# A change to a kernel

A Trainium2 kernel in raw Bass. Each change is traced through the code before it is run; then its result is given, and at the end why.

## The inputs

From the reference program:

~~~python
D_MODEL = 2048
BATCH = 1
SEQ = 512
DEPTH = 1
HEAD_DIM = 128
MIX_W = D_MODEL
RET_HEADS = (MIX_W // 2) // HEAD_DIM
RET_W = RET_HEADS * HEAD_DIM
RET_CHUNK = 128
DSA_HEADS = (MIX_W // 2) // HEAD_DIM
DSA_KV_HEADS = 2
DSA_W = DSA_HEADS * HEAD_DIM
DSA_KV_W = DSA_KV_HEADS * HEAD_DIM
IDX_HEADS = 16
IDX_DIM = 64
TOPK_MAX = 256
Q_BLOCK = 128
D_FF = 4 * D_MODEL
N_MOD = 6
IN_SPLITS = (RET_W, RET_W, RET_W, RET_W,
             DSA_W, DSA_KV_W, DSA_KV_W,
             IDX_HEADS * IDX_DIM, IDX_DIM, IDX_HEADS)
IN_WIDTH = sum(IN_SPLITS)
EPS = 1e-6
kernel_name = "hybrid_retention_dsa_adaln_block"
_drawn_inputs = setup_inputs
def setup_inputs(seed: int = 0) -> dict:
    key = jax.random.key(seed)
    ks = jax.random.split(key, 16)
    nrm = jax.random.normal
    f32 = jnp.float32
    return {
        "x": nrm(ks[0], (BATCH, SEQ, D_MODEL), f32),
        "c": nrm(ks[1], (BATCH, D_MODEL), f32),
        "w_ada": nrm(ks[2], (DEPTH, D_MODEL, N_MOD * D_MODEL), f32) * (0.5 * D_MODEL ** -0.5),
        "b_ada": nrm(ks[3], (DEPTH, N_MOD * D_MODEL), f32) * 0.01,
        "norm1_g": 1.0 + 0.02 * nrm(ks[4], (DEPTH, D_MODEL), f32),
        "norm2_g": 1.0 + 0.02 * nrm(ks[5], (DEPTH, D_MODEL), f32),
        "w_in": nrm(ks[6], (DEPTH, D_MODEL, IN_WIDTH), f32) * (D_MODEL ** -0.5),
        "ret_beta": 1.0 + 0.02 * nrm(ks[7], (DEPTH, RET_W), f32),
        "q_norm_g": 1.0 + 0.02 * nrm(ks[8], (DEPTH, HEAD_DIM), f32),
        "k_norm_g": 1.0 + 0.02 * nrm(ks[9], (DEPTH, HEAD_DIM), f32),
        "idx_k_norm_g": 1.0 + 0.02 * nrm(ks[10], (DEPTH, IDX_DIM), f32),
        "dsa_beta": 1.0 + 0.02 * nrm(ks[11], (DEPTH, DSA_W), f32),
        "w_out": nrm(ks[12], (DEPTH, MIX_W, D_MODEL), f32) * (MIX_W ** -0.5),
        "w_mlp1": nrm(ks[13], (DEPTH, D_MODEL, D_FF), f32) * (D_MODEL ** -0.5),
        "w_mlp2": nrm(ks[14], (DEPTH, D_FF, D_MODEL), f32) * (D_FF ** -0.5),
    }
def setup_inputs(seed=0):
    import zlib
    import numpy as np
    out = dict(_drawn_inputs(seed))
    spreads = {}
    factors = {'b_ada': 3.281,
     'norm1_g': 8.0,
     'norm2_g': 21.226,
     'ret_beta': 36.558,
     'q_norm_g': 8.0,
     'k_norm_g': 8.0,
     'idx_k_norm_g': 8.0,
     'dsa_beta': 25.912}
    for name, (base, spread) in spreads.items():
        noise = np.random.default_rng([zlib.crc32(name.encode()), seed]).standard_normal(out[name].shape)
        drawn = base * np.exp(spread * noise) if base else spread * noise
        out[name] = __import__('jax').numpy.asarray(drawn.astype(out[name].dtype))
    for name, factor in factors.items():
        out[name] = (out[name] * factor).astype(out[name].dtype)
    return out
~~~

## The kernel

This version passes the check below. Parts that the changes do not touch are left out, as marked.

~~~python
import math
import numpy as np
import concourse.bass as bass
from concourse import mybir
F32 = mybir.dt.float32
F32R = mybir.dt.float32r
ALU = mybir.AluOpType
ACT = mybir.ActivationFunctionType
P = 128
L = 512
D = 2048
NB = L // P
KT = D // P
FF = 4 * D
HEADS = 8
KV = 2
PER_KV = HEADS // KV
HW = HEADS * P
IDX_HEADS, IDX_DIM = 16, 64
# ... lines 20 to 28 left out
SMALL = IDX_DIM + IDX_HEADS
HI, LO = 0, 1
PASSES = ((HI, HI), (HI, LO), (LO, HI))
V_C, V_N1, V_N2, V_RB, V_DB, V_QG, V_KG, V_IG, V_ROWS = 0, 16, 32, 48, 56, 64, 65, 66, 67
C_ID, C_CAUSAL, C_NEG, C_ONES, C_COS, C_SIN, C_QDEC, C_KDEC, C_END = (
    0, 128, 256, 384, 512, 768, 1024, 1056, 1088)
U_SMALL, U_IQ, U_LOOP, PER_G = 4, 5, 7, 10
IQ_EARLY = 3
EARLY = 4 * P + IQ_EARLY * P
LATE = P + SMALL
IQ_ORDER = (0, 1, 2, 7, 3, 4, 5, 6)
Q_SMALL, Q_IQ = 4 * U_SMALL, 4 * U_IQ
U_WO = U_LOOP + KV * PER_G
U_MLP = U_WO + 8
# ... lines 43 to 45 left out
Q_LOOP, Q_WO, Q_MLP = 4 * U_LOOP, 4 * U_WO, 4 * U_MLP
# ... lines 47 to 52 left out
ROUNDS = (2, 2, 2, 2, 3, 4, 3, 3, 2, 3, 3, 3, 3, 3, 3, 3, 4)
Q_INDEX = 24
INDEX_ITEMS = (6, 6, 6, 6, 4, 4, 4, 4, 4, 4)
# ... lines 56 to 62 stand in the diff
Q_HEAD = max(ADA_SUM_AT) + 2
ADA_EARLY = [n for n in range(ADA_PIECES) if n % 2 and ADA_AT[n] < Q_LOOP + Q_TURN_AT - 1]
ADA_LATE = [n for n in range(ADA_PIECES) if n % 2 and Q_LOOP + Q_TURN_AT - 1 <= ADA_AT[n] < Q_LOOP + PER_GQ + 23]
# ... lines 66 to 69 left out
class Steps:
    def __init__(self, eng, sem):
        self.eng, self.sem, self.n = eng, sem, 0
    def step(self, ins):
        ins.then_inc(self.sem, 1)
        self.n += 1
    def link(self, ins):
        self.step(ins)
        self.eng.wait_ge(self.sem, self.n)
    def wait(self):
        self.eng.wait_ge(self.sem, self.n)
def build(nc, x, vecs, b_ada, consts, w_ada, w_in, w_out, w_mlp1, w_mlp2, out):
    base = 16512
    def at(name, offset, shape, dt=F32):
        return nc.alloc_sbuf_tensor_at(name, shape, dt, offset=base + offset)
    h = at("h", 0, [P, KT, 2, L], F32R)
    raw = at("raw", 65536, [P, 2, 4096])
    w_hi = at("w_hi", 98304, [P, 4, 1024], F32R)
    w_lo = at("w_lo", 114688, [P, 4, 1024], F32R)
# ... lines 89 to 95 left out
    RB = XR + 32768
    con = at("con", RB, [P, C_END])
# ... lines 98 to 114 left out
    w_idx = small("w_idx", NB, IDX_HEADS)
    q_gain = small("q_gain", 8)
    RC = RB + 4352 + 2048
    part_rows = at("part_rows", RC, [P, L])
    ada_acc = [part_rows, at("ada_acc1", RC + 2048, [P, L])]
    ada_rows = [at("ada_rows0", RC + 4096, [P, 4, 512]), at("ada_rows1", XR + 24576, [P, 4, 512]),
                at("ada_rows2", XR + 8192, [P, 4, 512])]
    score = at("score", RC + 12288, [P, 1280])
    pT = at("pT", RC + 12288, [P, 1280])
    masks = at("masks", RC + 17408, [P, 1280])
    nat = at("nat", RC + 22528, [P, NB, L])
    prob = at("prob", RC + 22528, [P, 1280])
    k_nat = at("k_nat", RC + 22528, [P, NB, KV * P])
# ... lines 128 to 133 stand in the diff
    rot = at("rot", RC + 34816, [P, 2, 256])
    junk = at("junk", RC + 34816, [P, L])
    shift_part = at("shift_part", RC + 34816, [P, L])
    c_wide = at("c_wide", RC + 2048, [P, KT, 32])
    stage = at("stage", RC + 36864, [P, 2, L])
    tmp1 = at("tmp1", RC + 36864, [P, 2, L])
    diag1 = at("diag1", RC + 36864, [P, NB, P])
# ... lines 141 to 149 stand in the diff
    ss = at("ss", RC, [P, L])
    diag2 = at("diag2", RC + 2048, [P, NB, P])
    mid = at("mid", RC, [P, 8, 2, L], F32R)
    relu = at("relu", RC + 32768, [P, 2, L])
    out_nat = at("out_nat", RC + 32768, [P, 2, L])
    sq = at("sq", RC + 36864, [P, 2, L])
    pj = nc.alloc_psum_tensor("pj", [P, 4, L], F32)
    pa = nc.alloc_psum_tensor("pa", [P, 4, L], F32)
    xT_dram = nc.dram_tensor("xT_dram", (P, KT, L), F32).ap()
    ret_dram = nc.dram_tensor("ret_dram", (4, L, HW), F32).ap()
    ident, causal = con[:, C_ID:C_ID + P], con[:, C_CAUSAL:C_CAUSAL + P]
    neg, ones = con[:, C_NEG:C_NEG + P], con[:, C_ONES:C_ONES + P]
    sem = nc.alloc_semaphore
# ... lines 163 to 169 left out
    v_taken, nat_stored = sem("v_taken"), sem("nat_stored")
    ret_landed = [sem(f"ret_landed{i}") for i in range(3)]
    out_stored = [sem("out_stored0"), sem("out_stored1")]
    hi_done, lo_done, chunk_used = sem("hi_done"), sem("lo_done"), sem("chunk_used")
    proj_done, proj_free = sem("proj_done"), sem("proj_free")
# ... lines 175 to 179 left out
    ms_ready, rstd_ready = sem("ms_ready"), sem("rstd_ready")
    c_wide_ready = sem("c_wide_ready")
    first_used, first_taken = sem("first_used"), sem("first_taken")
# ... lines 183 to 188 stand in the diff
    idx_added = sem("idx_added")
    q_squared, q_turned, qT_ready = sem("q_squared"), sem("q_turned"), sem("qT_ready")
    rg_exp, stage_ready = sem("rg_exp"), sem("stage_ready")
    logits_done, logits_ready = sem("logits_done"), sem("logits_ready")
# ... lines 193 to 252 left out
    def items_at(q):
        m = q - Q_INDEX
        return range(sum(INDEX_ITEMS[:m]), sum(INDEX_ITEMS[:m + 1])) if 0 <= m < len(INDEX_ITEMS) else ()
# ... lines 256 to 267 left out
    ADA_AFTER, after = {}, 0
    for n in range(2, ADA_PIECES):
        after = max(after, ada_place(n)[2] - 1)
        ADA_AFTER.setdefault(after, []).append(n)
    block = nc.Block()
    with block:
        @block.sync
        def _(sp):
            def ada_piece(n):
                (sec, k), (b, _, freed) = divmod(n, 4), ada_place(n)
                if n == 0:
                    sp.wait_ge(first_used, 32)
                if n == ADA_EARLY[0]:
                    sp.wait_ge(xT_stored, 16)
                    sp.wait_ge(t_ready, KT)
                if n == ADA_LATE[0]:
                    sp.wait_ge(idx_done, len(ITEMS))
                need(sp, ada_added, freed)
                col = 2 * D + 512 * sec
                sp.dma_start(ada_rows[b][:], ada_v[:, 4 * k:4 * k + 4, col:col + 512]).then_inc(ada_landed[b], 16)
            def store(g, gr, tb):
                use = 8 * g + 4 * (gr - GR_RQ) + tb
                sp.wait_ge(stage_ready, use + 1)
                sp.dma_start(ret_dram[gr - 1, P * tb:P * tb + P, 512 * g:512 * g + 512],
                             stage[:, use % 2, :]).then_inc(ret_stored[use % 2], 16)
            def store_nat(kind, g, taken, count):
                sp.wait_ge(taken, count)
                sp.dma_start(ret_dram[kind, :, 512 * g:512 * g + 512].rearrange("(b p) n -> p b n", p=P),
                             nat[:]).then_inc(nat_stored, 16)
            def load_head(k):
                g = k // 4
                if k == 0:
                    sp.wait_ge(mod_taken, 8 + ADA_SUMS)
                elif k == 1:
                    sp.wait_ge(y_ready, HEADS)
                elif k == 2:
                    sp.wait_ge(nat_stored, 64)
                else:
                    sp.wait_ge(z_ready, k - 2)
                for s in range(2):
# ... lines 308 to 314 stand in the diff
                    g, r = divmod(q - Q_LOOP, PER_GQ)
                    if r == 15:
                        store_nat(0, g, proj_free, 8 + 16 * g + 8)
# ... lines 318 to 329 left out
            def after_unit(u):
                if u == U_WO - 1:
                    load_head(2)
                    sp.wait_ge(yd_ready, HEADS)
                    sp.wait_ge(xT_stored, 16)
                    sp.dma_start(resid[:], xT_dram).then_inc(resid_landed, 16)
                for k in {U_WO: (3,), U_WO + 1: (4, 5), U_WO + 2: (6, 7)}.get(u, ()):
                    load_head(k)
            def load_unit(u):
# ... lines 339 to 341 left out
                sp.dma_start(dst, unit_source(u)).then_inc(raw_landed[u % 2], 16)
# ... lines 343 to 348 left out
            sp.dma_start(con[:], consts).then_inc(const_landed, 16)
            for s in range(2):
                sp.dma_start(x_nat[:, s, :], x[P * s:P * s + P, :]).then_inc(x_landed[s], 16)
            for t in range(4):
                first_piece(0, t)
            for s in range(2):
                sp.wait_ge(x_turned, 4 * s + 4)
                sp.wait_ge(x_squared, s + 1)
                sp.dma_start(x_nat[:, s, :], x[P * (s + 2):P * (s + 3), :]).then_inc(x_landed[s], 16)
# ... lines 358 to 360 left out
            for cc in range(1, 4):
                for t in range(8):
                    if t == 4:
                        if cc == 1:
                            sp.wait_ge(x_turned, 16)
                            sp.wait_ge(x_squared, 4)
# ... lines 367 to 370 left out
            sp.wait_ge(x_taken, 16)
            sp.dma_start(xT_dram, resid[:]).then_inc(xT_stored, 16)
# ... lines 373 to 378 left out
            with sp.Fori(0, STEPS) as c:
                for m in range(PER_C):
                    u = U_MLP + m
                    sp.wait_ge(lo_done, 4 * (u - 1) + 4 * PER_C * c)
                    if m < 4:
                        a, hf = divmod(m, 2)
# ... lines 385 to 390 left out
        def _(act):
            def split_hi(u, j, trip=0):
# ... lines 393 to 395 left out
                act.activation(split_chunk(w_hi, u, j), raw_chunk(u, j), ACT.Copy).then_inc(hi_done, 1)
            def take_first(cc, sec):
                act.wait_ge(first_used, 8 * cc + 4 * sec + 4)
                need(act, mod_summed, cc)
                act.activation((shift_part if sec else part_rows)[:], pa[:, 3, :], ACT.Copy).then_inc(first_taken, 1)
# ... lines 401 to 404 left out
            def softmax_exp(hd):
                act.wait_ge(logits_ready, hd + 1)
# ... lines 407 to 411 left out
            def take_pT(hd):
                for kb in TURN_ORDER:
                    (bank, col), width = TURN_AT[kb], L - P * kb
                    act.wait_ge(p_turned, 3 * hd + bank + 1)
                    act.activation(pT[:, PT_AT[kb]:PT_AT[kb] + width], pa[:, bank, col:col + width],
                                   ACT.Copy).then_inc(pT_ready, 1)
            def take_iq(tile, place, bank, q):
                act.wait_ge(chunk_used, q + 1)
# ... lines 420 to 422 left out
                act.activation(iqT[:, tile, :], bank, ACT.Copy).then_inc(iq_ready, 1)
            def take_group(g, group, done):
                for tb in range(NB):
                    if tb < 3:
                        act.wait_ge(proj_done, 3 * (1 + group + 5 * g) + tb + 1)
                    else:
                        act.wait_ge(chunk_used, Q_LOOP + PER_GQ * g + 8 * group + 8)
# ... lines 430 to 436 left out
                    act.activation(nat[:, tb, :], pj[:, tb, :], ACT.Copy).then_inc(done, 1)
            def square_q(g, tb):
                if tb == 0 and g > 0:
                    act.wait_ge(logits_ready, PER_KV * g)
                act.wait_ge(proj_free, 8 + 16 * g + tb + 1)
# ... lines 442 to 445 left out
            def take_qT(g):
                if g == 0:
                    act.wait_ge(ada_added, ADA_EARLY[-1] + 1)
                for j in range(PER_KV):
                    act.wait_ge(q_turned, 4 * g + j + 1)
                    act.activation(qT[:, j, :], pa[:, j, :], ACT.Copy, scale=q_gain[:, 0:1]).then_inc(qT_ready, 1)
            def before_split(q):
                if Q_LOOP <= q < Q_WO:
                    g, r = divmod(q - Q_LOOP, PER_GQ)
                    if r in (7, 15):
                        take_group(g, r // 8, proj_free)
                    if r == 39:
                        take_group(g, 4, v_taken)
# ... lines 459 to 465 stand in the diff
                act.wait_ge(idx_done, n + 1)
                need(act, idx_added, n - 1)
                act.activation(stage[:, n % 2, 0:span(i)], pa[:, n % 4, 0:span(i)], ACT.Relu).then_inc(idx_taken, 1)
            def slot(q):
                if q == Q_SMALL - 1:
                    for t in range(IQ_EARLY):
# ... lines 472 to 477 stand in the diff
                for n in items_at(q + 1):
                    index_relu(n)
                if Q_LOOP <= q < Q_WO:
# ... lines 481 to 489 left out
                if q == Q_WO - 3:
                    act.wait_ge(chunk_used, Q_WO - 4)
                    act.wait_ge(y_ready, HEADS)
                    for t in range(HEADS):
                        act.activation(h[:, t, HI, :], y_raw[:, t, :], ACT.Copy).then_inc(yd_hi, 1)
                if q == Q_WO - 1:
# ... lines 496 to 503 stand in the diff
                        act.activation(qkT[:, b, :], pa[:, b, :], ACT.Copy).then_inc(qkT_ready, 1)
                if Q_WO + 3 <= q < Q_WO + 16 and q % 2:
                    retention_hi((q - Q_WO - 3) // 2)
                if q == Q_WO + 15:
                    retention_hi(7)
            def retention_hi(k):
                act.wait_ge(z_turned, k + 1)
                act.activation(h[:, 8 + k, HI, :], pa[:, 0, :], ACT.Copy,
# ... lines 512 to 514 left out
            for tb in range(NB):
                if tb == 1:
                    act.wait_ge(rows_taken, 2)
                    act.activation(csilu[:, 1, :], vec[:, V_C:V_C + KT], ACT.Exp, scale=-1.0).then_inc(silu_exp, 1)
# ... lines 519 to 524 left out
                for q in range(4):
                    act.wait_ge(x_turned, 4 * tb + q + 1)
                    act.activation(resid[:, 4 * q:4 * q + 4, P * tb:P * tb + P],
                                   pj[:, q, :].rearrange("p (k t) -> p k t", k=4), ACT.Copy).then_inc(x_taken, 1)
# ... lines 529 to 551 left out
            def relu_tile(n, c):
                a, j = divmod(n, 4)
                act.wait_ge(chunk_used, 4 * (U_MLP + 2 * a + 1) + j + 1 + 32 * c)
# ... lines 555 to 558 left out
                act.activation(relu[:, n % 2, :], (pa if a else pj)[:, j, :], ACT.Relu).then_inc(relu_done, 1)
            def mid_high(n, c):
                act.wait_ge(sq_ready, 8 * c + n + 1)
                act.activation(mid[:, n, HI, :], sq[:, n % 2, :], ACT.Copy).then_inc(mid_hi, 1)
# ... lines 563 to 629 left out
        def _(dve):
# ... lines 631 to 642 left out
            dve.tensor_tensor(csilu[:, 0, :], csilu[:, 1, :], vec[:, V_C:V_C + KT], ALU.mult).then_inc(silu_ready, 1)
# ... lines 644 to 657 left out
            def spread(stat, diag, ready_count):
                dve.wait_ge(rstd_ready, ready_count)
                for tb in range(NB):
                    dve.tensor_scalar(diag[:, tb, :], ident, stat[:, tb:tb + 1], None, ALU.mult).then_inc(diag_ready, 1)
# ... lines 662 to 665 left out
            def modulate(kt, which, src, rstd, tmp, shift_col, ready, hi_sem, done, go):
                if go == 0:
                    need(dve, done, kt - 1)
                    dve.scalar_tensor_tensor(tmp[:, kt % 2, :], src[:, kt, :], gain[:, which, kt:kt + 1], rstd,
                                             ALU.mult, ALU.mult).then_inc(ready, 1)
                else:
                    dve.wait_ge(hi_sem, kt + 1)
                    dve.scalar_tensor_tensor(h[:, kt, LO, :], tmp[:, kt % 2, :], mod[:, shift_col + kt:shift_col + kt + 1],
                                             h[:, kt, HI, :].bitcast(F32), ALU.add, ALU.subtract).then_inc(done, 1)
            for cc in range(4):
                if cc == 0:
                    dve.wait_ge(x_squared, NB)
                    dve.tensor_scalar(ms[:, 0:NB], ms[:, 0:NB], 1.0 / D, EPS, ALU.mult, ALU.add).then_inc(ms_ready, 1)
# ... lines 679 to 691 left out
            def bank_ready(u_last, ni, b):
                if b < 3:
                    dve.wait_ge(proj_done, 3 * ni + b + 1)
                else:
                    dve.wait_ge(chunk_used, 4 * u_last + 4)
            def mean_square(src, n, width):
                places = L // width
                for i in range(n):
                    if i % places == 0:
                        own.wait()
                    at_ = width * (i % places)
                    own.step(dve.tensor_tensor_reduce(junk[:, at_:at_ + width], src(i), src(i), 1.0, 0.0, ALU.mult, ALU.add,
                                                      ms[:, i:i + 1]))
# ... lines 705 to 715 stand in the diff
            def scale_small():
                dve.wait_ge(rstd_ready, 3)
                for tb in range(NB):
                    for twice in range(2):
                        dve.tensor_scalar(ik2[:, tb, twice, :], ik_nat[:, tb, :], ms[:, tb:tb + 1], None,
                                          ALU.mult).then_inc(ik_ready, 1)
            def take_kv():
                dve.wait_ge(xT_stored, 16)
                for tb in range(NB):
                    bank_ready(U_SMALL - 1, 0, tb)
                    own.step(dve.tensor_copy(k_nat[:, tb, :], pj[:, tb, 0:KV * P]))
                    dve.tensor_copy(v_nat[:, tb, :], pj[:, tb, KV * P:]).then_inc(proj_free, 1)
                own.wait()
                mean_square(lambda i: k_nat[:, i // 2, P * (i % 2):P * (i % 2) + P], 8, P)
            def scale_k():
                dve.wait_ge(rstd_ready, 2)
                for i in range(8):
                    k_i = k_nat[:, i // 2, P * (i % 2):P * (i % 2) + P]
                    dve.tensor_scalar(k_i, k_i, ms[:, i:i + 1], None, ALU.mult).then_inc(k_ready, 1)
            def take_kT():
                for g in range(KV):
                    dve.wait_ge(k_turned, g + 1)
                    dve.tensor_scalar(kT[:, g, :], pa[:, 1 + g, :], vec[:, V_KG:V_KG + 1], None,
                                      ALU.mult).then_inc(kT_ready, 1)
            def take_ikT():
                dve.wait_ge(ik_turned, 1)
                dve.tensor_scalar(ikT[:], pa[:, 0, :], vec[:, V_IG:V_IG + 1], None, ALU.mult).then_inc(ikT_ready, 1)
            def index_item(n):
# ... lines 744 to 747 left out
                if hh == 0:
                    dve.tensor_scalar(dst, src, w_col, None, ALU.mult).then_inc(idx_added, 1)
                else:
                    dve.wait_ge(idx_added, n)
                    dve.scalar_tensor_tensor(dst, src, w_col, dst, ALU.mult, ALU.add).then_inc(idx_added, 1)
# ... lines 753 to 763 left out
            def mean_q(g):
                dve.wait_ge(q_squared, 16 * g + 16)
                dve.tensor_scalar(ms[:], ms[:], 1.0 / P, EPS, ALU.mult, ALU.add).then_inc(ms_ready, 1)
            def take_rotated(g, gr):
                dec = C_QDEC if gr == GR_RQ else C_KDEC
                for tb in range(NB):
# ... lines 770 to 779 left out
                    own.step(dve.tensor_tensor(s3[:, :, :, 1], x3[:, :, :, 0], sin, ALU.mult))
                    own.step(dve.tensor_tensor(r0, x3[:, :, :, 1], sin, ALU.mult))
                    dve.tensor_tensor(r1, x3[:, :, :, 1], cos, ALU.mult).then_inc(proj_free, 1)
                    own.wait()
                    own.step(dve.tensor_tensor(s3[:, :, :, 0], s3[:, :, :, 0], r0, ALU.subtract))
                    dve.wait_ge(proj_free, 8 + 16 * g + 4 * gr + tb + 1)
                    own.link(dve.tensor_tensor(s3[:, :, :, 1], s3[:, :, :, 1], r1, ALU.add))
                    sh = stage[:, use % 2, :].rearrange("p (h d) -> p h d", h=4)
# ... lines 788 to 793 stand in the diff
                    own.step(dve.tensor_tensor_reduce(
                        prob[:, MASK_AT[i]:MASK_AT[i] + span(i)], pa[:, bank, col:col + span(i)],
                        masks[:, MASK_AT[i]:MASK_AT[i] + span(i)], 1.0, -3.0e38, ALU.add, ALU.max, mx[:, i:i + 1]))
                own.wait()
                g, j = divmod(hd, PER_KV)
                dve.wait_ge(rstd_ready, 4 + g)
                dve.scalar_tensor_tensor(mx[:, 4:8], mx[:, 0:4], -1.0, q_rstd(j), ALU.mult,
                                         ALU.mult).then_inc(logits_ready, 1)
            def normalise(hd):
                dve.wait_ge(exp_done, 4 * hd + 4)
                own.link(dve.reciprocal(sums[:, 4:8], sums[:, 0:4]))
                for i in range(NB):
                    p_i = prob[:, MASK_AT[i]:MASK_AT[i] + span(i)]
                    dve.tensor_scalar(p_i, p_i, sums[:, 4 + i:5 + i], None, ALU.mult).then_inc(p_ready, 1)
            def take_y(hd):
                dve.wait_ge(pv_done, hd + 1)
                dve.tensor_scalar(y_raw[:, hd, :], pa[:, 3, :], vec[:, V_DB + hd:V_DB + hd + 1], None,
                                  ALU.mult).then_inc(y_ready, 1)
# ... lines 812 to 828 left out
            for q in range(Q_WO):
# ... lines 830 to 832 left out
                    take_kv()
                if q == Q_SMALL + 1:
# ... lines 835 to 841 stand in the diff
                if q == Q_IQ + 2:
                    take_ikT()
                for n in items_at(q):
# ... lines 845 to 872 left out
            def add_out(v, last):
                t = v % KT
                dve.wait_ge(chunk_used, 4 * U_WO + v + 1)
# ... lines 876 to 879 left out
                dve.scalar_tensor_tensor(resid[:, t, :], pj[:, t % 4, :], mod[:, 2 * KT + t:2 * KT + t + 1],
                                         resid[:, t, :], ALU.mult, ALU.add).then_inc(added, 1)
                if last:
# ... lines 883 to 891 left out
                    else:
                        dve.tensor_tensor(sq[:, 1, :], resid[:, t, :], resid[:, t, :], ALU.mult).then_inc(ss_ready, 1)
# ... lines 894 to 898 left out
            def ret_inner(k):
                dve.wait_ge(inner_done, k + 1)
                dve.tensor_tensor(innerT[:].rearrange("p (n c) -> p n c", n=NB),
                                  pa[:, 3, :].rearrange("p (n c) -> p n c", n=NB),
                                  causal.unsqueeze(1).to_broadcast([P, NB, P]), ALU.mult).then_inc(inner_ready, 1)
            def ret_norm(k):
# ... lines 905 to 913 left out
                for n in range(NB):
                    own.step(dve.tensor_scalar(z[:, n, :], pa[:, 3, P * n:P * n + P], bn2[:, n, 0:1], ms[:, n:n + 1],
                                               ALU.subtract, ALU.mult))
                own.wait()
                dve.tensor_tensor(z[:], z[:], gate_e[k % 2][:].rearrange("p (b d) -> p b d", b=NB),
                                  ALU.mult).then_inc(z_ready, 1)
            def silu_gate(k):
                e = gate_e[k % 2][:]
# ... lines 922 to 928 stand in the diff
                                         h[:, 8 + k, HI, :].bitcast(F32), ALU.mult, ALU.subtract).then_inc(yr_ready, 1)
            silu_gate(0)
# ... lines 931 to 949 left out
            dve.tensor_scalar(ms[:, 0:NB], pa[:, 2, 0:NB], 1.0 / D, EPS, ALU.mult, ALU.add).then_inc(ms_ready, 1)
# ... lines 951 to 957 left out
            def mlp_step(c, last):
                for n in range(9):
                    if n < 8:
# ... lines 961 to 963 left out
                        dve.tensor_tensor(sq[:, n % 2, :], relu[:, n % 2, :], relu[:, n % 2, :],
                                          ALU.mult).then_inc(sq_ready, 1)
                    if n > 0:
                        dve.wait_ge(mid_hi, 8 * c + n)
                        dve.tensor_tensor(mid[:, n - 1, LO, :], sq[:, (n - 1) % 2, :],
                                          mid[:, n - 1, HI, :].bitcast(F32), ALU.subtract).then_inc(mid_ready, 1)
                dve.wait_ge(mid_ready, 8 * c + 8)
                dve.wait_ge(added, 32 + 16 * c)
                for t in range(KT):
                    v, j = divmod(t, 4)
                    dve.wait_ge(chunk_used, 4 * (U_MLP + 4 + v) + j + 1 + 32 * c)
# ... lines 975 to 980 left out
        def _(pe):
            def product(dst, lhs, rhs, start, stop):
                for n, (a, b) in enumerate(PASSES):
                    last = pe.matmul(dst, lhs[a], rhs[b], start=start and n == 0, stop=stop and n == 2)
                return last
            def turn(dst, src):
                return pe.transpose(dst, src, ident)
            def tokens_chunk(u, j, k0, is_first, is_last, freed, count, items=()):
                pe.wait_ge(lo_done, 4 * u + j + 1)
                for tb in range(NB):
                    if is_first and j == 0 and freed is not None:
                        pe.wait_ge(freed, count + tb + 1)
                    for kk in range(2):
                        kt = k0 + 2 * j + kk
                        cols = slice(512 * kk, 512 * kk + 512)
                        last = product(pj[:, tb, :], [h[:, kt, s, P * tb:P * tb + P] for s in (HI, LO)],
                                       [w_hi[:, j, cols], w_lo[:, j, cols]],
                                       is_first and j == 0 and kk == 0, is_last and j == 3 and kk == 1)
                    if is_last and j == 3 and tb < 3:
                        last.then_inc(proj_done, 1)
                    if tb == NB - 1:
                        last.then_inc(chunk_used, 1)
# ... lines 1003 to 1008 stand in the diff
                for kk in range(8):
                    if ready is not None:
                        pe.wait_ge(ready, count + kk + 1)
                    last = product(bank, [w[:, j, P * kk:P * kk + P] for w in (w_hi, w_lo)],
                                   [src[:, k0 + kk, s, :] for s in (HI, LO)], start and kk == 0, stop and kk == 7)
                    if kk == 7:
                        last.then_inc(chunk_used, 1)
                    if last_head is not None and kk == 5:
# ... lines 1017 to 1029 left out
            def spread(diag, count):
                pe.wait_ge(diag_ready, count)
# ... lines 1032 to 1060 left out
            def early_chunk(kt):
                j = kt % 4
                pe.wait_ge(h_ready, kt + 1)
                pe.wait_ge(lo_done, kt + 1)
# ... lines 1065 to 1069 left out
                for t in range(IQ_EARLY):
                    cols = slice(512 + P * t, 512 + P * t + P)
                    last = product(pa[:, t, :], [w_hi[:, j, cols], w_lo[:, j, cols]],
                                   [h[:, kt, s, :] for s in (HI, LO)], kt == 0, kt == KT - 1)
                last.then_inc(chunk_used, 1)
            turn_x(0)
            pe.wait_ge(rows_landed, 32)
            pe.transpose(pa[:, 0, 0:96], rows[0:96, 0, :], con[0:96, C_ID:C_ID + 96]).then_inc(rows_turned, 1)
            pe.transpose(pa[:, 1, 0:V_ROWS], rows[0:V_ROWS, 1, :],
                         con[0:V_ROWS, C_ID:C_ID + V_ROWS]).then_inc(rows_turned, 1)
# ... lines 1080 to 1098 left out
            for j in range(4):
                pe.wait_ge(lo_done, Q_SMALL + j + 1)
                if j == 0:
                    pe.wait_ge(mod_taken, 8)
                for kk in range(4):
# ... lines 1104 to 1118 stand in the diff
                    pe.wait_ge(iq_ready, IQ_EARLY)
                    for g in range(KV):
                        for tb in range(NB):
                            last = turn(pa[:, 1 + g, P * tb:P * tb + P], k_nat[:, tb, P * g:P * g + P])
# ... lines 1123 to 1135 left out
            def index_item(n):
# ... lines 1137 to 1145 left out
                pe.wait_ge(iq_ready, 4 if n < 24 else 8)
                pe.matmul(pa[:, n % 4, 0:span(i)], iqT[rows, hh // 2, P * i:P * i + P], ikT[rows, 0:span(i)],
                          start=True, stop=True).then_inc(idx_done, 1)
# ... lines 1149 to 1159 stand in the diff
                for n in ada_sum_at(q):
                    later_mod(n)
            def q_transposes(g):
                pe.wait_ge(proj_free, 8 + 16 * g + 4)
                bank3_free()
                for j in range(PER_KV):
                    for tb in range(NB):
                        last = turn(pa[:, j, P * tb:P * tb + P], nat[:, tb, P * j:P * j + P])
# ... lines 1168 to 1179 left out
            def p_transposes(hd):
                pe.wait_ge(p_ready, 4 * hd + 4)
# ... lines 1182 to 1189 left out
            def head_out(hd):
                g = hd // PER_KV
                bank3_free()
                for kb in range(NB):
                    pe.wait_ge(pT_ready, 4 * hd + (1, 2, 4, 4)[kb])
# ... lines 1195 to 1199 left out
            for q in range(Q_LOOP, Q_WO):
                g, r = divmod(q - Q_LOOP, PER_GQ)
                group, hf = r // 8, r % 8 // 4
                if group == 0:
# ... lines 1204 to 1210 stand in the diff
                    p_transposes(4 * g + TURNS_AT.index(r))
                if r in OUTS_AT:
                    head_out(4 * g + OUTS_AT.index(r))
# ... lines 1214 to 1217 left out
            def ret_turn(k):
                pe.wait_ge(ret_landed[k % 3], 64 * (k // 3 + 1))
                bank3_free()
                need(pe, yr_ready, k - 1)
# ... lines 1222 to 1231 stand in the diff
                pe.wait_ge(qkT_ready, 2 * k + 2)
                need(pe, z_ready, k)
                for n in range(NB):
                    last = pe.matmul(pa[:, 3, P * n:P * n + P], qkT[:, 1, P * n:P * n + P], qkT[:, 0, P * n:P * n + P],
                                     start=True, stop=True)
                last.then_inc(inner_done, 1)
            def ret_out(k):
# ... lines 1239 to 1245 stand in the diff
                                         start=False, stop=True)
                last.then_inc(o_done, 1)
            def ret_back(k):
                pe.wait_ge(z_ready, k + 1)
                pe.wait_ge(qkT_ready, 2 * min(k + 2, HEADS))
                for n in range(NB):
                    last = turn(pa[:, 0, P * n:P * n + P], z[:, n, :])
# ... lines 1253 to 1275 left out
            for part in range(2):
                pe.wait_ge(ss_ready, part + 1)
                for tb in range(NB):
                    cols = slice(P * tb, P * tb + P)
# ... lines 1280 to 1288 left out
            def first_unit():
                for kks, banks in (((0, 1, 2, 3), ()), ((4, 5, 6, 7), range(4))):
                    order = [(j, kk) for j in banks for kk in kks] if banks else [(j, kk) for kk in kks for j in range(4)]
                    for j, kk in order:
                        if kk == 0:
                            pe.wait_ge(lo_done, 4 * U_MLP + j + 1)
                        if j == 0:
                            pe.wait_ge(h2_ready, kk + 1)
                        last = product(pj[:, j, :], [w[:, j, P * kk:P * kk + P] for w in (w_hi, w_lo)],
                                       [h[:, kk, s, :] for s in (HI, LO)], kk == 0, False)
                        if kk == 7:
                            last.then_inc(chunk_used, 1)
            def second_first(c):
                for kks in (range(7), (7,)):
                    for j in range(2):
                        if kks[0] == 0:
                            pe.wait_ge(relu_done, j + 1 + 8 * c)
                            pe.wait_ge(lo_done, 4 * (U_MLP + 4) + j + 1 + 32 * c)
# ... lines 1307 to 1313 left out
            def mlp_step(c, final=False, first=False):
                if first:
                    first_unit()
                for m in range(1 if first else 0, 4):
                    a, hf = divmod(m, 2)
# ... lines 1319 to 1362 left out
        for hd in range(HEADS):
# ... lines 1364 to 1391 left out
~~~

## The check

Each version is built for the chip and then run in the instruction-level simulator with its race detector on. The run must end, and the outputs must be finite and agree with the reference within bounds. A version can fail by a data race, a semaphore race, a deadlock, NaN or inf, wrong values, a read of memory that it has not written, or a refusal by the build. The simulator fills memory that was never written with NaN and refuses most reads of bytes that still belong to an earlier tile.

## Change 1, to the kernel above

~~~diff
--- before.py
+++ after.py
@@ -56,7 +56,7 @@
 Q_ADA = 16
 ADA_SUMS = 16
 ADA_PIECES = 4 * ADA_SUMS
-ADA_REST = (32, 35, 38, 41, 44, 47, 51, 52, 59, 60, 91, 92)
+ADA_REST = (*range(31, 49, 2), *range(49, 53), 59, 60, 91, 92, 94, 96, 98)
 ADA_AT = [q for q in range(Q_ADA, Q_WO) if q not in ADA_REST][:ADA_PIECES]
 ADA_SUM_AT = [next(q for q in range(ADA_AT[4 * n + 3] + 2, Q_WO) if (q - Q_LOOP) % PER_GQ not in (11, 24, 28, 31, 36))
               for n in range(ADA_SUMS)]
@@ -128,6 +128,7 @@
     ik_nat = at("ik_nat", RC + 26624, [P, NB, IDX_DIM])
     ik2 = at("ik2", RC + 27648, [P, NB, 2, IDX_DIM])
     ikT = at("ikT", RC + 30720, [P, L])
+    small_rows = at("small_rows", RC + 30720, [P, L])
     rstd1 = at("rstd1", RC + 32768, [P, L])
     x_junk = at("x_junk", RC + 12288, [P, D])
     rows = at("rows", RC + 20480, [P, 2, P])
@@ -141,9 +142,9 @@
     x_nat = at("x_nat", 65536 + 16384, [P, 2, D])
     first = [at("ada_first0", 12 * 4096, [P, 2048]), at("ada_first1", 14 * 4096, [P, 2048]),
              at("ada_first2", RC + 4096, [P, 2048]), at("ada_first3", RC + 22528, [P, 2048])]
-    ret = at("ret", RC, [P, 3, 4, NB, P])
-    qkT = at("qkT", RC + 24576, [P, 2, L])
-    innerT = at("innerT", RC + 28672, [P, L])
+    ret = [at("ret0", RC, [P, 4, NB, P]), at("ret1", RC + 8192, [P, 4, NB, P]), at("ret2", RC + 22528, [P, 4, NB, P])]
+    qkT = at("qkT", RC + 16384, [P, 2, L])
+    innerT = at("innerT", RC + 20480, [P, L])
     state = at("state", RC + 30720, [P, 3, P])
     z = at("z", RC + 32768, [P, NB, P])
     gate_e = [at("gate_e0", RC + 34816, [P, L]), at("gate_e1", RC + 38912, [P, L])]
@@ -183,6 +184,7 @@
     ada_added = sem("ada_added")
     mod_summed, mod_taken = sem("mod_summed"), sem("mod_taken")
     t_ready, h_hi, h_ready = sem("t_ready"), sem("h_hi"), sem("h_ready")
+    small_taken, small_turned = sem("small_taken"), sem("small_turned")
     ik_ready, ik_turned, ikT_ready = sem("ik_ready"), sem("ik_turned"), sem("ikT_ready")
     k_ready, k_turned, kT_ready = sem("k_ready"), sem("k_turned"), sem("kT_ready")
     iq_ready, idx_done, idx_taken = sem("iq_ready"), sem("idx_done"), sem("idx_taken")
@@ -308,7 +310,7 @@
                     sp.wait_ge(ret_stored[s], 64 * (g + 1))
                 sp.wait_ge(nat_stored, 32 * (g + 1))
                 for kind in range(4):
-                    sp.dma_start(ret[:, k % 3, kind], ret_dram[kind, :, P * k:P * k + P]
+                    sp.dma_start(ret[k % 3][:, kind], ret_dram[kind, :, P * k:P * k + P]
                                  .rearrange("(b p) d -> p b d", p=P)).then_inc(ret_landed[k % 3], 16)
             def slot(q):
                 if Q_LOOP <= q < Q_WO:
@@ -459,7 +461,7 @@
             def gate_exp(k):
                 act.wait_ge(ret_landed[k % 3], 64 * (k // 3 + 1))
                 need(act, z_ready, k - 1)
-                act.activation(gate_e[k % 2][:], ret[:, k % 3, 0].rearrange("p b d -> p (b d)"), ACT.Exp,
+                act.activation(gate_e[k % 2][:], ret[k % 3][:, 0].rearrange("p b d -> p (b d)"), ACT.Exp,
                                scale=-1.0).then_inc(rg_exp, 1)
             def index_relu(n):
                 i, hh = ITEMS[n]
@@ -472,6 +474,7 @@
                         take_iq(t, t, pa[:, t, :], q)
                 if q == Q_IQ - 1:
                     take_iq(IQ_ORDER[3], 3, pa[:, 3, :], q)
+                    act.activation(small_rows[0:SMALL, :], pj[0:SMALL, 3, :], ACT.Copy).then_inc(small_taken, 1)
                 if Q_IQ + 4 <= q < Q_LOOP:
                     j = q - Q_IQ - 4
                     take_iq(IQ_ORDER[4 + j], 4 + j, pj[:, j, :], q)
@@ -496,8 +499,6 @@
                     gate_exp(0)
                 if Q_WO < q < Q_WO + 14 and q % 2:
                     gate_exp((q - Q_WO + 1) // 2)
-                if q == Q_WO:
-                    act.wait_ge(nat_stored, 64)
                 if Q_WO <= q < Q_WO + 16 and q % 2 == 0:
                     for b in range(2):
                         act.wait_ge(qk_turned, q - Q_WO + b + 1)
@@ -705,11 +706,11 @@
                 own.wait()
                 dve.tensor_scalar(ms[:, 0:n], ms[:, 0:n], 1.0 / width, EPS, ALU.mult, ALU.add).then_inc(ms_ready, 1)
             def take_small():
+                dve.wait_ge(small_turned, 1)
                 for tb in range(NB):
-                    dve.wait_ge(chunk_used, 4 * U_SMALL + 4)
-                    own.step(dve.tensor_copy(ik_nat[:, tb, :], pj[:, tb, 0:IDX_DIM]))
-                    dve.tensor_scalar(w_idx[:, tb, :], pj[:, tb, IDX_DIM:SMALL], (IDX_HEADS * IDX_DIM) ** -0.5, None,
-                                      ALU.mult).then_inc(proj_free, 1)
+                    own.step(dve.tensor_copy(ik_nat[:, tb, :], pa[:, 0, P * tb:P * tb + IDX_DIM]))
+                    dve.tensor_scalar(w_idx[:, tb, :], pa[:, 0, P * tb + IDX_DIM:P * tb + SMALL],
+                                      (IDX_HEADS * IDX_DIM) ** -0.5, None, ALU.mult).then_inc(proj_free, 1)
                 own.wait()
                 dve.wait_ge(k_ready, 8)
                 mean_square(lambda tb: ik_nat[:, tb, :], NB, IDX_DIM)
@@ -788,6 +789,8 @@
                     d_ = con[:, dec + 8 * tb + 4 * g:dec + 8 * tb + 4 * g + 4].unsqueeze(2).to_broadcast([P, 4, P])
                     dve.tensor_tensor(sh, sh, d_, ALU.mult).then_inc(stage_ready, 1)
             def masked_logits(hd):
+                if hd % PER_KV == 0:
+                    dve.wait_ge(nat_stored, 32 * (hd // PER_KV) + 16)
                 for i in (0, 2, 1, 3):
                     bank, col = LOGIT_AT[i]
                     dve.wait_ge(logits_done, 3 * hd + bank + 1)
@@ -835,7 +838,7 @@
                     scale_k()
                 if q == Q_SMALL + 2:
                     take_kT()
-                if q == Q_IQ - 1:
+                if q == Q_IQ:
                     take_small()
                 if q == Q_IQ + 1:
                     scale_small()
@@ -922,7 +925,7 @@
                 dve.wait_ge(rg_exp, k + 1)
                 own.link(dve.tensor_scalar(e, e, 1.0, None, ALU.add))
                 own.link(dve.reciprocal(e, e))
-                own.link(dve.tensor_tensor(e, e, ret[:, k % 3, 0].rearrange("p b d -> p (b d)"), ALU.mult))
+                own.link(dve.tensor_tensor(e, e, ret[k % 3][:, 0].rearrange("p b d -> p (b d)"), ALU.mult))
             def ret_low(k):
                 dve.wait_ge(yr_hi, k + 1)
                 dve.scalar_tensor_tensor(h[:, 8 + k, LO, :], pa[:, 0, :], vec[:, V_RB + k:V_RB + k + 1],
@@ -1003,6 +1006,18 @@
                     if tb % 2 == 0:
                         for n in items[tb:tb + 2]:
                             index_item(n)
+            def tokens_pair(u, freed, count):
+                for tb in range(NB):
+                    pe.wait_ge(freed, count + tb + 1)
+                    for j in range(2):
+                        if tb == 0:
+                            pe.wait_ge(lo_done, 4 * u + j + 1)
+                        for kk in range(2):
+                            cols = slice(512 * kk, 512 * kk + 512)
+                            last = product(pj[:, tb, :], [h[:, 2 * j + kk, s, P * tb:P * tb + P] for s in (HI, LO)],
+                                           [w_hi[:, j, cols], w_lo[:, j, cols]], j == 0 and kk == 0, False)
+                        if tb == NB - 1:
+                            last.then_inc(chunk_used, 1)
             def features_chunk(q, src, k0, bank, start, stop, ready=None, count=0, trip=0, items=(), last_head=None):
                 j = q % 4
                 pe.wait_ge(lo_done, q + 1 + 32 * trip)
@@ -1104,15 +1119,12 @@
                     cols = slice(LATE * kk, LATE * kk + P)
                     product(pa[:, 3, :], [w_hi[:, j, cols], w_lo[:, j, cols]],
                             [h[:, 4 * j + kk, s, :] for s in (HI, LO)], j == 0 and kk == 0, j == 3 and kk == 3)
-                for tb in range(NB):
-                    if j == 0:
-                        pe.wait_ge(proj_free, tb + 1)
-                    for kk in range(4):
-                        cols = slice(LATE * kk + P, LATE * kk + LATE)
-                        last = product(pj[:, tb, 0:SMALL],
-                                       [h[:, 4 * j + kk, s, P * tb:P * tb + P] for s in (HI, LO)],
-                                       [w_hi[:, j, cols], w_lo[:, j, cols]],
-                                       j == 0 and kk == 0, j == 3 and kk == 3)
+                if j == 0:
+                    pe.wait_ge(proj_free, NB)
+                for kk in range(4):
+                    cols = slice(LATE * kk + P, LATE * kk + LATE)
+                    last = product(pj[0:SMALL, 3, :], [w_hi[:, j, cols], w_lo[:, j, cols]],
+                                   [h[:, 4 * j + kk, s, :] for s in (HI, LO)], j == 0 and kk == 0, j == 3 and kk == 3)
                 last.then_inc(chunk_used, 1)
                 if j == 2:
                     pe.wait_ge(k_ready, 8)
@@ -1149,11 +1161,18 @@
                 done["items"] += 1
             for q in range(Q_IQ, Q_LOOP):
                 hf, j = divmod(q - Q_IQ, 4)
-                if hf == 0:
-                    pe.wait_ge(proj_free, 4 + j + 1)
+                if q == Q_IQ + 3:
+                    pe.wait_ge(small_taken, 1)
                 features_chunk(q, h, 8 * hf, pj[:, j, :], hf == 0, hf == 1, items=items_at(q))
+                if q == Q_IQ:
+                    pe.wait_ge(small_taken, 1)
+                    for tb in range(NB):
+                        last = pe.transpose(pa[:, 0, P * tb:P * tb + SMALL], small_rows[0:SMALL, P * tb:P * tb + P],
+                                            con[0:SMALL, C_ID:C_ID + SMALL])
+                    last.then_inc(small_turned, 1)
                 if q == Q_IQ + 2:
                     pe.wait_ge(ik_ready, 8)
+                    pe.wait_ge(proj_free, 8)
                     for tb in range(NB):
                         last = turn(pa[:, 0, P * tb:P * tb + P], ik2[:, tb].rearrange("p a b -> p (a b)"))
                     last.then_inc(ik_turned, 1)
@@ -1204,7 +1223,10 @@
                     freed, count = (v_taken, 4 * g - 4) if g else (iq_ready, 4)
                 else:
                     freed, count = proj_free, 8 + 16 * g + 4 * (group - 1)
-                tokens_chunk(q // 4, q % 4, 8 * hf, hf == 0, hf == 1, freed, count, items_at(q))
+                if r in (24, 32):
+                    tokens_pair(q // 4, freed, count)
+                elif r not in (25, 33):
+                    tokens_chunk(q // 4, q % 4, 8 * hf, hf == 0, hf == 1, freed, count, items_at(q))
                 if r == Q_TURN_AT:
                     q_transposes(g)
                 if r in TURNS_AT:
@@ -1222,10 +1244,10 @@
                 need(pe, state_ready, k)
                 for b, kind in enumerate((1, 2)):
                     for n in range(NB):
-                        last = turn(pa[:, b, P * n:P * n + P], ret[:, k % 3, kind, n, :])
+                        last = turn(pa[:, b, P * n:P * n + P], ret[k % 3][:, kind, n, :])
                     last.then_inc(qk_turned, 1)
                 for n in range(NB - 1):
-                    last = pe.matmul(pa[:, 2, P * n:P * n + P], ret[:, k % 3, 2, n, :], ret[:, k % 3, 3, n, :],
+                    last = pe.matmul(pa[:, 2, P * n:P * n + P], ret[k % 3][:, 2, n, :], ret[k % 3][:, 3, n, :],
                                      start=True, stop=True)
                 last.then_inc(state_done, 1)
             def ret_inner(k):
@@ -1239,7 +1261,7 @@
                 pe.wait_ge(inner_ready, k + 1)
                 pe.wait_ge(state_ready, k + 1)
                 for n in range(NB):
-                    last = pe.matmul(pa[:, 3, P * n:P * n + P], innerT[:, P * n:P * n + P], ret[:, k % 3, 3, n, :],
+                    last = pe.matmul(pa[:, 3, P * n:P * n + P], innerT[:, P * n:P * n + P], ret[k % 3][:, 3, n, :],
                                      start=True, stop=n == 0)
                     if n > 0:
                         last = pe.matmul(pa[:, 3, P * n:P * n + P], qkT[:, 0, P * n:P * n + P], state[:, n - 1, :],
~~~

### Trace

1. Hunks in order.
 - `ADA_REST`: positions of the 64 ada pieces and their sums.
 - New `small_rows` at RC+30720, on the bytes of `ikT`.
 - `ret` split in three: RC, RC+8192, RC+22528. `qkT` moves to RC+16384, `innerT` to RC+20480.
 - Semaphores `small_taken`, `small_turned`.
 - `load_head` and `gate_exp` are reindexed.
 - ACT copies `pj[0:SMALL, 3, :]` to `small_rows` at Q_IQ-1.
 - ACT loses `wait_ge(nat_stored, 64)` at Q_WO.
 - `take_small` reads `pa` bank 0 and moves from Q_IQ-1 to Q_IQ.
 - `masked_logits` gains a `nat_stored` wait.
 - `silu_gate` is reindexed.
 - New `tokens_pair`.
 - The small projection becomes features-first in `pj` bank 3.
 - PE transposes it back at Q_IQ, with new waits at Q_IQ+2 and Q_IQ+3.
 - `tokens_pair` is used at r = 24 and 32; r = 25 and 33 issue no chunk.
 - The retention matmuls are reindexed.

2. Ada positions. Q_LOOP=28, PER_GQ=40, Q_WO=108. The new rest set has 20 entries, so 92-20=72 places remain for 64 pieces. ADA_AT is 16..30 (15 pieces), 32,34,..,48 (9), 53..58 (6), 61..90 (30), 93,95,97,99 (4): 64. Sums start from AT[3]=19 at 21, then 25, 29, 34, 42, 50, 58; AT[31]=62 gives 64, whose r=36 is excluded, so 65; then 68, 72, 76, 80, 84, 88; AT[59]=90 gives 92, r=24, so 93; AT[63]=99 gives 101. Every `next` finds a value, and Q_HEAD=103 < 108.

3. Do the late odd pieces lose their buffer? `ADA_LATE` ends below 28+40+23=91, so n=61 (q=95) and n=63 (q=99) fall in neither list. Previously the last piece sat at 89. Buffer and freed count come from `ada_place`, whose lines are left out; the consumer, `need(sp, ada_added, freed)`, takes whatever it returns. The bound 91 stands apart from the lists' end, which reads as a provided third case. No fault is shown by the printed lines, but the point stays partly open.

4. The head load at 103 writes ret0, RC..RC+8192, over `part_rows`, `ada_acc1` and half of `ada_rows0`. `sp.wait_ge(mod_taken, 8 + ADA_SUMS)` requires all 16 sums taken, the last at q=101. Closed.

5. Small projection, PE. At j=0 PE waits `proj_free` 4: `take_kv` increments once per tb after both copies of that bank, so all four `pj` banks are free. Each j adds 4 products of three passes to `pj[0:80, 3, :]`: lhs 80 columns (208·kk+128 to 208·kk+208, at most 832 of 1024), rhs 512 tokens, one bank. Start is set only at j=0, kk=0, and `pa` bank 3 is a different bank. The written quadrants, 0-95, hold one group only. PASSES is symmetric in HI and LO, so swapping operands keeps the value.

6. ACT at q=19: `take_iq` first waits `chunk_used` 20, which is the increment of the last small matmul. The copy reads 80 partitions and writes `small_rows[0:80]`. Bytes RC+30720..32768: `first3` ends at RC+30720, `ik2` at RC+29696, `rstd1` starts at RC+32768, and `ikT` is not yet written. The next writer is `take_ikT`, behind `ik_turned`; DVE waited on `small_turned` before that, so the transposes had finished reading.

7. PE at q=20 writes `pj` bank 0, released by `proj_free` 4. Banks 1 and 2 follow likewise at 21 and 22. At 23 `small_taken` 1 guards bank 3 against the ACT copy. The transposes take [80,128] against an 80x80 identity and give [128,80] at columns 128·tb of `pa` bank 0, all within 512. The bank's earlier reader was the `take_iq` of tile 0, covered by `pe.wait_ge(iq_ready, IQ_EARLY)`. `ik_nat` reads columns 0..63 and `w_idx` 64..79, all written. `proj_free` still rises by four to 8. At q=22 PE waits `ik_ready` 8 and `proj_free` 8 before it writes bank 0 again.

8. Can `take_small` at DVE iteration 20 block PE chunk 20? It needs `small_turned`, issued after `features_chunk(20)`, which needs `lo_done` 21. The low split's position is left out. The passing code waited in iteration 19 for `chunk_used` 20, which needed `lo_done` 20, so the low split of q=19 did not wait for the takes in iteration 19. The same order likely supplies lo 20 here. `rstd_ready` 3 is produced in lines left out.

9. `tokens_pair` by hand, g=0, r=24: q=52, u=13, freed `proj_free` 8+8=16. tb=0 waits 17, then lo 53 for j=0 and lo 54 for j=1; kt is 0,1 then 2,3. Here hf=0, so k0 is 0 as in `8 * hf`. Start comes only with j=0, kk=0; stop is False. At tb=3 j=0 increments `chunk_used` to 53 and j=1 to 54, the same total as two chunks. r=26 continues with j=2 and `is_first and j == 0` false. For r=32, q=60, count 20. Index items end at q=33, so the ignored `items` are empty. The later group g=1 gives q=92 and 100 with counts 32 and 36 in the same form.

10. Does the wait for lo of r=25 close a cycle? The split of q=53 reuses slot 1, last used by q=49, already consumed. The excluded set (11, 24, 28, 31, 36) suggests `head_out` at r=24, after the pair. `OUTS_AT`, like `TURNS_AT`, is left out. On ACT, `slot(q)` runs `index_relu` for items of q+1, so the high split of q+1 already precedes it. The sum at q=93 follows the pair and is taken no earlier than its own iteration. Nothing printed shows the cycle.

11. `nat_stored` in `masked_logits`: head 0 waits 16. Only the first store (kind 0, g=0) can be out, since the V store needs `v_taken` from r=39, past p_transposes that depend on this head's logits. Head 4 waits 48, the full sum of three stores, while the fourth depends on head 4 again. No other increment can stand in. The store waits for `proj_free` 16 from ACT at r=15, not for logits.

12. Moved retention buffers. ret2 at RC+22528..30720 covers exactly `nat` and `prob`. `load_head(2)` waits `nat_stored` 64, and the last V copy into `nat` precedes `prob`'s last use being long over; `after_unit` places it at the end of the loop, and the V copy itself must follow `prob`. `qkT` RC+16384..20480 covers the end of `pT` and part of `masks`; ACT waits `y_ready` HEADS at Q_WO-3, after the last head's mask and pT reads. `innerT` ends at RC+22528, before ret2. `qkT` no longer touches `nat`, so the removed ACT wait guarded bytes it no longer writes. Reloads still wait `z_ready` k-2 for the same slot.

13. Weighing: the new aliases, counts and banks close on printed lines. The riskiest new access is the ACT copy out of `pj` bank 3 into `small_rows`, closed by `chunk_used` 20 before it and `small_taken` at Q_IQ+3 after it. What remains is the earlier demand of `tokens_pair` for lo q+1 against the unseen placement of the low split, and `ada_place` for n=61 and 63. The forecast is a pass, with deadlock as the main alternative.

Verdict before the run: it passes the check (chance of passing: 77 in 100).

### Result

The version passed the check.

## Why change 1 passed

A near version failed with a data race:

~~~text
RaceCondition: Single-core race (core 0)
WRITE(prob_83) without proper synchronization with prior op READ(nat_82) that updates nat_stored to 16, but this WRITE only waited on nat_stored >= 0. The prior op is SDMA packets on HWDGE queue of SP (qSPDynamicHW) engines 0,1,2,3,4,5,6,7,8,9,10,11,12,13,14,15 (#74 on engine 0).
Prior Instruction I-267 :  SP DMACopy wait:S[proj_free]>=16 out=[dt.float32@ret_dram_set:[[1024, 128], [131072, 4], [1, 512]]] in=[dt.float32@nat_82_set:[[2048, 128], [512, 4], [1, 512]]] queue=qSPDynamicHW mode=Copy oob_is_err=True cce_op=AluOpType.bypass single_packet=False ant_dge_precooked=True  update:S[nat_stored]+=16
[cut]
~~~

From that version to this one:

~~~diff
--- before.py
+++ after.py
@@ -790,4 +790,6 @@
                     dve.tensor_tensor(sh, sh, d_, ALU.mult).then_inc(stage_ready, 1)
             def masked_logits(hd):
+                if hd % PER_KV == 0:
+                    dve.wait_ge(nat_stored, 32 * (hd // PER_KV) + 16)
                 for i in (0, 2, 1, 3):
                     bank, col = LOGIT_AT[i]
~~~

`nat` and `prob` both start at RC+22528. `store_nat(0, g, proj_free, 8 + 16 * g + 8)` makes SP read `nat` for the DMA to `ret_dram`, and `masked_logits` then writes `prob` on the Vector engine. The tightest place is therefore the first head of each group.

The near version differs only by lacking `dve.wait_ge(nat_stored, 32 * (hd // PER_KV) + 16)`. Its message names that pair: READ(nat_82) by I-267, which waits `proj_free` >= 16 and raises `nat_stored` to 16, against WRITE(prob_83), which waited only on `nat_stored >= 0`.

The rule comes from the DMA skill page: data movement is complete only at the full semaphore increment. Waiting on what preceded the DMA's issue orders nothing after it.

The thresholds are exact. Head 0 waits 16, the first store. Head 4 waits 48: the first store, the V store of g=0 and the first store of g=1. The V store of each group follows that group's `v_taken` at r=39, so it cannot supply the count early.

`masked_logits` in the kernel before the change has no such wait. What protected it there is not printed. The moved ada schedule is a likely reason the cover went, but no run shown separates it.

On a chip. No chip run of this version is shown, and a pass in the simulator leaves that open.

The trace in hindsight. The forecast was right. Step 11 decided it: it checks the counts 16 and 48 and finds no cycle, but it never says that the wait protects `prob` from the DMA read of `nat`. Step 13 names `small_rows` as the riskiest access, while the near run shows `nat` and `prob`.

Step 12 is false in "covers exactly `nat` and `prob`": `nat` fills RC+22528 to RC+30720, but `prob` is 5120 bytes and ends at RC+27648. It also leaves ret1 (RC+8192 to RC+16384) over `pT` unchecked; `load_head(1)` waits `y_ready` HEADS. Step 13 therefore claims too much in "the new aliases, counts and banks close on printed lines": the order of the last `prob` reads and the V copy before `load_head(2)` rests on lines left out.

Steps 3, 8, 10 and part of 12 rested on left-out lines (`ada_place`, the low split, `TURNS_AT`, the order around `load_head(2)`). The pass settles those doubts for the simulator only.

To carry over. When a change moves DMA pieces or buffers around a tile whose bytes alias one that a store reads, check that the first write under the other name is ordered after the store's completion, as here by a wait on the store's own completion count, and recount that threshold for each group.
